# A change to a kernel

A Trainium2 kernel in raw Bass. Each change is traced through the code before it is run; then its result is given, and at the end why.

## The inputs

From the reference program:

~~~python
D_MODEL = 1024
BATCH = 1
SEQ = 2048
DEPTH = 2
DEC_BATCH = 8
DEC_SEQ = 4
PAST_LEN = 4096
PAGE_SIZE = 128
HEAD_DIM = 128
H_A = 4
H_B = 4
H_C = 4
H_D = 4
W_A = H_A * HEAD_DIM
W_B = H_B * HEAD_DIM
W_C = H_C * HEAD_DIM
W_D = H_D * HEAD_DIM
CONV_W = 4
CHUNK = 64
Q_BLOCK = 128
D_BRANCHES = ((128, 1), (512, 4), (2048, 16))
D_WIN_MAX = 2048
RET_DECAY_EXP0 = 5.0
ALIBI_MAX_BIAS = 8.0
FORGET_BIAS_INIT = 3.0
EPS = 1e-6
N_EVEN = (DEPTH + 1) // 2
N_ODD = DEPTH // 2
EVEN_SPLITS = (W_A, W_A, W_A, W_A, H_A, H_A, W_B, W_B, W_B, W_B)
ODD_SPLITS = (W_C, W_C, W_C, W_C, H_C, W_D, W_D, W_D, W_D)
EVEN_IN = 4 * W_A + 2 * H_A + 4 * W_B
ODD_IN = 4 * W_C + H_C + 4 * W_D
kernel_name = 'hybrid_deltanet_retention_fox_dilated_step'
F32 = jnp.float32
~~~

The reference program's inputs, by name, type and shape:

~~~text
x_prompt: float32 [1, 2048, 1024]
x_sample: float32 [8, 4, 1024]
cache_fox_k: float32 [320, 1, 128, 4, 128]
cache_fox_v: float32 [320, 1, 128, 4, 128]
cache_fox_logf: float32 [320, 1, 128, 4]
page_table: int32 [8, 32]
cache_win_k: float32 [1, 8, 2048, 4, 128]
cache_win_v: float32 [1, 8, 2048, 4, 128]
state_delta: float32 [1, 8, 4, 128, 128]
state_delta_conv: float32 [1, 8, 3, 1536]
state_ret: float32 [1, 8, 4, 128, 128]
norm_even: float32 [1, 1024]
w_in_even: float32 [1, 1024, 4104]
conv_w: float32 [1, 4, 1536]
a_log: float32 [1, 4]
dt_bias: float32 [1, 4]
a_norm: float32 [1, 128]
b_norm: float32 [1, 512]
w_out_even: float32 [1, 1024, 1024]
norm_odd: float32 [1, 1024]
w_in_odd: float32 [1, 1024, 4100]
c_q_norm: float32 [1, 128]
c_k_norm: float32 [1, 128]
f_bias: float32 [1, 4]
d_q_norm: float32 [1, 128]
d_k_norm: float32 [1, 128]
w_out_odd: float32 [1, 1024, 1024]
~~~

## The kernel

This version passes the check below. Parts that the changes do not touch are left out, as marked.

~~~python
from contextlib import ExitStack
import numpy as np
import concourse.bass as bass
from concourse import mybir
from concourse.alu_op_type import AluOpType as ALU
F32 = mybir.dt.float32
I32 = mybir.dt.int32
ACT = mybir.ActivationFunctionType
X = mybir.AxisListType.X
P = 128
D_MODEL = 1024
KT = D_MODEL // P
T = 2048
TILES = T // P
B = 8
L = 4
# ... lines 17 to 21 left out
HD = H * P
G = 4
PAGE = 128
NPG = 32
NPHYS = 320
WBUF = 2048
WT = 7
# ... lines 29 to 36 left out
def shape_constants():
# ... lines 38 to 61 left out
    c["page_reset"] = np.broadcast_to((np.arange(H * NPG) % NPG != 0)[None, :], (P, H * NPG))
# ... lines 63 to 89 left out
    for h in range(H):
# ... lines 91 to 95 left out
        ds = s[None, :] - s[:, None]
        ret[h, :TS, 258:290] = np.where(same & (ds >= 0), np.exp(np.maximum(ds, 0) * lg[h]) * SCALE, 0)
# ... lines 98 to 101 left out
    reset[0, 0:T:P] = 0
    reset[0, T::L] = 0
    return {"c_pack": pack, "c_window": window, "c_ret": ret, "c_reset": reset}, names
RET = 324
def window_rows():
    g = np.arange(96)[:, None] * 16 + np.arange(4)[None, :]
    return np.concatenate([g.reshape(-1), np.arange(1536, 2048)])
def repeat(ap, axis, n):
    ap = ap.unsqueeze(axis)
    shape = list(ap.shape)
    shape[axis] = n
    return ap.broadcast_to(shape)
def clear(nc, sems):
    with nc.Block() as block:
        @block.gpsimd
        def _(pool):
            for s in sems[0::5]:
                pool.sem_clear(s)
        @block.vector
        def _(dve):
            for s in sems[1::5]:
                dve.sem_clear(s)
        @block.scalar
        def _(act):
            for s in sems[2::5]:
                act.sem_clear(s)
        @block.sync
        def _(sp):
            for s in sems[3::5]:
                sp.sem_clear(s)
        @block.tensor
        def _(pe):
            for s in sems[4::5]:
                pe.sem_clear(s)
class Chip:
    pass
def load_tokens(nc, k, io):
# ... lines 139 to 148 stand in the diff
                   (k.g_odd, io.norm_odd[0].rearrange("(k p) -> p k", p=P)),
                   (k.b_norm, io.b_norm[0].rearrange("(k p) -> p k", p=P)),
                   (k.vec[:, 0:1], io.a_norm[0].unsqueeze(1)), (k.vec[:, 1:2], io.c_q_norm[0].unsqueeze(1)),
                   (k.vec[:, 2:3], io.c_k_norm[0].unsqueeze(1)), (k.vec[:, 3:4], io.d_q_norm[0].unsqueeze(1)),
                   (k.vec[:, 4:5], io.d_k_norm[0].unsqueeze(1)),
                   (k.small[32:36, 0:1], io.a_log[0].unsqueeze(1)), (k.small[32:36, 1:2], io.dt_bias[0].unsqueeze(1)),
                   (k.small[0:4, 2:3], io.f_bias[0].unsqueeze(1)),
                   (k.pages, io.page_table.rearrange("b n -> (b n)").unsqueeze(0))]
        @block.sync
        def _(sp):
            sp.dma_start(k.pack, io.c_pack).then_inc(const_loaded, 16)
# ... lines 160 to 170 stand in the diff
        @block.tensor
        def _(pe):
            pe.wait_ge(const_loaded, 16)
            pe.wait_ge(rows_loaded, 32)
            for j in range(12):
                last = pe.transpose(k.ps[2][:, j * 28:(j + 1) * 28], conv_rows[:, j * P:(j + 1) * P], k.c("ident")[0:28, 0:28])
# ... lines 177 to 189 stand in the diff
        def _(dve):
            dve.wait_ge(rows_turned, 1)
            dve.tensor_copy(k.conv_cols.rearrange("p a b -> p (a b)"), k.ps[2][:, 0:336]).then_inc(rows_copied, 1)
            for t in range(TILES + 1):
                n = P if t < TILES else TS
                dve.wait_ge(x_turned, 2 * t + 1)
                dve.tensor_copy(k.xT[:, 0:4, t * P:t * P + n],
                                k.ps[0].rearrange("p (j n) -> p j n", j=4)[:, :, 0:n]).then_inc(left_copied, 1)
        @block.scalar
        def _(act):
            for t in range(TILES + 1):
                n = P if t < TILES else TS
                act.wait_ge(x_turned, 2 * t + 2)
                act.copy(k.xT[:, 4:8, t * P:t * P + n],
                         k.ps[1].rearrange("p (j n) -> p j n", j=4)[:, :, 0:n]).then_inc(right_copied, 1)
    clear(nc, [const_loaded, vec_loaded, *x_loaded, rows_loaded, rows_turned, rows_copied, x_turned, left_copied, right_copied])
def token_norms(nc, k, io):
    with ExitStack() as c:
        sem = lambda n: c.enter_context(nc.semaphore(n))
        squared, added, summed, logged, rooted = sem("squared"), sem("added"), sem("summed"), sem("logged_x"), sem("rooted")
        w_loaded, w_scaled = sem("w_loaded_first"), sem("w_scaled_first")
        load_weights, scale_weights = head_weights(k, io, "A", 0, w_loaded, w_scaled)
        sq = c.enter_context(nc.sbuf_tensor("sq", [P, 2, NT], F32))
        total = c.enter_context(nc.sbuf_tensor("sq_total", [P, NT], F32))
        block = c.enter_context(nc.Block())
        @block.sync
        def _(sp):
            load_weights(sp)
        @block.gpsimd
        def _(pool):
            scale_weights(pool)
        @block.scalar
        def _(act):
            for j in range(KT):
                if j >= 2:
                    act.wait_ge(added, j - 1)
                act.activation(sq[:, j % 2, :], k.xT[:, j, :], ACT.Square).then_inc(squared, 1)
            act.wait_ge(summed, 1)
            for n in range(NC):
                act.activation(total[:, n * CH:(n + 1) * CH], k.ps[n][:, 0:CH], ACT.Ln, bias=k.eps,
                               scale=1.0 / D_MODEL).then_inc(logged, 1)
# ... lines 231 to 248 left out
def row_gates_even(nc, k, io):
    with ExitStack() as c:
        sem = lambda n: c.enter_context(nc.semaphore(n))
# ... lines 252 to 254 left out
        turned, cols_ready, stored = sem("gates_turned"), sem("gate_cols"), sem("g_stored")
        w = c.enter_context(nc.sbuf_tensor("gw", [P, KT, 36], F32))
        rows = c.enter_context(nc.sbuf_tensor("rows", [36, NT], F32))
        tmp = c.enter_context(nc.sbuf_tensor("rtmp", [36, NT], F32))
        tmp2 = c.enter_context(nc.sbuf_tensor("rtmp2", [36, NT], F32))
        reset = c.enter_context(nc.sbuf_tensor("reset", [36, NT], F32))
# ... lines 261 to 263 left out
        def _(sp):
# ... lines 265 to 270 left out
            sp.dma_start(io.scr_g, rows[HI, :]).then_inc(stored, 16)
            sp.wait_ge(stored, 16)
        @block.vector
        def _(dve):
# ... lines 275 to 293 left out
            for half in range(2):
                dve.wait_ge(turned, half + 1)
# ... lines 296 to 311 left out
        def _(pe):
# ... lines 313 to 321 left out
            for half in range(2):
# ... lines 323 to 327 left out
                last.then_inc(turned, 1)
    clear(nc, [w_loaded, w_zero, w_scaled, row_ready, row_taken, a_step, d_step, turned, cols_ready, stored])
def head_weights(k, io, branch, col, w_loaded, w_scaled):
# ... lines 331 to 334 left out
    def sync(sp):
        for m in range(4):
            sp.dma_start(k.w[:, :, m * P:(m + 1) * P], wv[:, :, bass.ds(col + offs[m], P)]).then_inc(w_loaded, 16)
# ... lines 338 to 342 left out
def project_head(nc, k, io, c, branch, h, dst):
    sem = lambda n: c.enter_context(nc.semaphore(f"{n}_{branch}"))
# ... lines 345 to 358 left out
    def vector(dve, at):
        m, n = divmod(at, NC)
        dve.wait_ge(proj_ready, at + 1)
        for out, a, b in dst(m, n):
            r = k.rstd[:, n * CH + a:n * CH + b]
            src = k.ps[at % 2][:, a:b]
            if len(out.shape) == 3:
                r = r.rearrange("p (x y) -> p x y", y=L)
                src = src.rearrange("p (x y) -> p x y", y=L)
            last = dve.tensor_tensor(out, src, r, ALU.mult)
# ... lines 369 to 372 left out
def feature_sums(pe, k, src):
    for n in range(NC):
        last = pe.matmul(k.ps[SUMS + n][:, 0:CH], k.c("ones"), src[:, n * CH:(n + 1) * CH], start=True, stop=True)
# ... lines 376 to 378 left out
        self.eng, self.sem, self.n = eng, sem, 0
# ... lines 380 to 383 left out
def head_A(nc, k, io, h):
    with ExitStack() as c:
        sbuf = lambda n, s: c.enter_context(nc.sbuf_tensor(n, s, F32))[:]
        sem = lambda n: c.enter_context(nc.semaphore(n))
# ... lines 388 to 424 left out
        def _(sp):
            sp.dma_start(g_row, io.scr_g[bass.ds(h, 1), :].broadcast_to([P, NT])).then_inc(s["g_loaded"], 16)
            sp.wait_ge(s["conv_out"], 1)
            for m in range(3):
                col = bass.ds(h * P + m * HD, P)
# ... lines 430 to 433 left out
            sp.dma_start(S0, io.state_delta[0, :, bass.ds(h, 1), :, :].rearrange("b o k v -> k (b o) v")).then_inc(s["s_loaded"], 16)
# ... lines 435 to 437 left out
            sp.dma_start(io.out_delta_prompt[0, 0, bass.ds(h, 1)].rearrange("o k v -> (o k) v"), S[:, TILES % 2, :]).then_inc(s["out_stored"], 16)
            sp.wait_ge(s["sn_kept"], 1)
            sp.dma_start(io.out_delta_sample[0, :, bass.ds(h, 1), :, :].rearrange("b o k v -> k (b o) v"), S0).then_inc(s["out_stored"], 16)
            for i in range(2):
                sp.wait_ge(s["post_ready"], i + 1)
                sp.dma_start(io.scr_o[bass.ds(h, 1)].rearrange("o p n -> (o p) n")[:, parts[i]], O[:, parts[i]]).then_inc(s["out_stored"], 16)
# ... lines 444 to 448 left out
        def _(pe):
# ... lines 450 to 490 left out
            for gi, (t0, ng, w) in enumerate(groups):
# ... lines 492 to 509 left out
                def turn(bank, src):
                    if gi == 0 and src == 2:
                        pe.wait_ge(s["silu_done"], 3)
                    for i in range(ng):
                        last = pe.transpose(k.ps[bank][0:w, hs[i]], Q[:, src, tok[i]], k.c("ident"))
                    last.then_inc(s["rows_turned"], 1)
                def products(todo, by_act=False):
                    nonlocal used, used_s, step
                    for h2, half in enumerate(halves):
# ... lines 519 to 523 left out
                        for bank, lhs, rhs in todo:
                            for i in half:
                                dst = place(bank, h2)[0:w, (i - half.start) * w:(i - half.start + 1) * w]
                                if rhs is None:
                                    last = pe.transpose(dst, lhs[0:w, sl[i]], idn)
                                else:
                                    last = pe.matmul(dst, lhs[0:w, sl[i]], rhs[0:w, sl[i]], start=True, stop=True)
# ... lines 531 to 591 left out
        def _(dve):
            d = Order(dve, s["dve_order"])
            for m in range(3):
                dve.memset(raw[:, m, 0:3], 0.0)
                last = dve.tensor_copy(raw[:, m, 3 + T:].rearrange("p (b r) -> p b r", r=7)[:, :, 0:3],
                                       k.conv_cols[:, bass.ds(h + m * H, 1), 0:24].rearrange("p o (b r) -> p (o b) r", r=3))
            d.after(last)
            cw = k.cw_head
            for m in range(3):
                last = dve.tensor_copy(cw[:, m, :], k.conv_cols[:, bass.ds(h + m * H, 1), 24:28].rearrange("p o r -> p (o r)"))
            d.after(last)
            d.after(dve.tensor_copy(hcol[:, 0:2, :], k.gate_cols[:, :, bass.ds(h, 1), :].rearrange("p u o t -> p u (o t)")))
# ... lines 604 to 609 left out
            def convolve(m, taps):
# ... lines 611 to 613 left out
                for j in taps:
                    for out, src in pieces:
                        if j == 0:
                            last = dve.tensor_scalar(out, src(0), cw[:, m, 0:1], None, ALU.mult)
                        else:
                            last = dve.scalar_tensor_tensor(out, src(j), cw[:, m, j:j + 1], out, ALU.mult, ALU.add)
# ... lines 620 to 663 left out
            for gi, (t0, ng, w) in enumerate(groups):
# ... lines 665 to 671 left out
                row = g_row[0:w, t0:t0 + ng * w].rearrange("p (g n) -> p g n", g=ng)
# ... lines 673 to 675 left out
                d.after(dve.tensor_tensor(v3(X0), row, gcol, ALU.subtract))
# ... lines 677 to 719 left out
                cp = lambda dst, bank: (lambda h2, half: dve.tensor_copy(part(dst, half), made(bank, h2, half)))
                plus = lambda dst, src, bank: (lambda h2, half: dve.tensor_tensor(part(dst, half), part(src, half), made(bank, h2, half), ALU.add))
                times = lambda dst, src, m: (lambda h2, half: dve.tensor_tensor(part(dst, half), part(src, half), hmask(m, half), ALU.mult))
# ... lines 723 to 766 left out
        def _(act):
            a = Order(act, s["act_order"])
            for b in (h, h + H):
                for dst, src in ((io.out_win_k_sample, io.cache_win_k), (io.out_win_v_sample, io.cache_win_v)):
                    act.dma_start(dst[0, bass.ds(b, 1), 0:WBUF - L].rearrange("b (g r) h d -> (b g) (r h d)", g=28),
                                  src[0, bass.ds(b, 1), L:WBUF].rearrange("b (g r) h d -> (b g) (r h d)", g=28)).then_inc(k.windows_shifted, 16)
# ... lines 773 to 799 left out
            def copy_product(dst, scale=1.0):
                nonlocal made
                for h2 in range(2):
                    made += 1
                    act.wait_ge(s["product"], made)
                    act.activation(dst[:, h2 * 2 * P:(h2 + 1) * 2 * P], place(5, h2), ACT.Copy, scale=scale).then_inc(s["operand_s"], 1)
            def keep_u(tile):
                act.wait_ge(s["u_made"], tile + 1)
                act.copy(u, u_bank).then_inc(s["u_kept"], 1)
            def keep_o(tile):
                act.wait_ge(s["o_made"], tile + 1)
                act.copy(O[:, tile * P:(tile + 1) * P], o_bank).then_inc(s["o_kept"], 1)
# ... lines 812 to 817 left out
            for gi, (t0, ng, w) in enumerate(groups):
# ... lines 819 to 833 left out
                else:
# ... lines 835 to 837 left out
                    for dst in (None, N2, N4, N, None, NTr, None, NTr, None, NTr, None):
                        if dst is None:
                            made += 2
                        else:
                            copy_product(dst)
# ... lines 843 to 859 left out
            act.copy(u[0:TS, :], k.ps[0][0:TS, 0:P]).then_inc(s["u_kept"], 1)
            act.wait_ge(s["o_made"], TILES + 1)
            act.copy(O[:, T:NT], k.ps[1][:, 0:TS]).then_inc(s["o_kept"], 1)
# ... lines 863 to 867 left out
    clear(nc, w_sems + list(s.values()))
def head_B(nc, k, io, h):
    with ExitStack() as c:
        sbuf = lambda n, s: c.enter_context(nc.sbuf_tensor(n, s, F32))[:]
        sem = lambda n: c.enter_context(nc.semaphore(n))
# ... lines 873 to 894 left out
        def _(sp):
            sp.dma_start(ret, io.c_ret[bass.ds(h, 1)].rearrange("o p n -> (o p) n")).then_inc(s["ret_loaded"], 16)
            sp.dma_start(R0, io.state_ret[0, :, bass.ds(h, 1), :, :].rearrange("b o k v -> k (b o) v")).then_inc(s["r0_loaded"], 16)
# ... lines 898 to 900 left out
            sp.dma_start(io.out_ret_prompt[0, 0, bass.ds(h, 1)].rearrange("o k v -> (o k) v"), R[:, TILES % 2, :]).then_inc(s["stored_b"], 16)
            sp.wait_ge(s["rn_kept"], 1)
            sp.dma_start(io.out_ret_sample[0, :, bass.ds(h, 1), :, :].rearrange("b o k v -> k (b o) v"), R0).then_inc(s["stored_b"], 16)
            for i in range(2):
                sp.wait_ge(s["post_b"], i + 1)
                sp.dma_start(io.scr_o[bass.ds(h + H, 1)].rearrange("o p n -> (o p) n")[:, parts[i]], O[:, parts[i]]).then_inc(s["stored_b"], 16)
# ... lines 907 to 982 left out
        def _(dve):
            d = Order(dve, s["order_b"])
            dve.memset(R[:, 0, :], 0.0)
            dve.tensor_copy(bn, k.b_norm[:, bass.ds(h, 1)])
# ... lines 987 to 1043 left out
        def _(act):
# ... lines 1045 to 1055 left out
            for tile in range(TILES + 1):
                n = P if tile < TILES else TS
                act.wait_ge(s["o_made"], tile + 1)
                act.copy(O[:, tile * P:tile * P + n], k.ps[6 + tile % 2][:, 0:n]).then_inc(s["o_kept_b"], 1)
# ... lines 1060 to 1072 left out
    clear(nc, w_sems + list(s.values()))
def output_projection(nc, k, io, layer):
    with ExitStack() as c:
        sem = lambda n: c.enter_context(nc.semaphore(f"{n}_{layer}"))
        wout = c.enter_context(nc.sbuf_tensor(f"wout{layer}", [P, KT, D_MODEL], F32))[:]
# ... lines 1078 to 1083 left out
        sq, total = [c.enter_context(nc.sbuf_tensor(f"{n}{layer}", [P, w, CH], F32))[:] for n, w in (("osq", 2), ("ototal", NC))]
# ... lines 1085 to 1140 left out
        def _(act):
            def log_sums(n):
                act.wait_ge(sq_summed, n + 1)
                act.activation(total[:, n, :], k.ps[4 + n % 2][:, 0:CH], ACT.Ln, bias=k.eps, scale=1.0 / D_MODEL).then_inc(logged, 1)
# ... lines 1145 to 1164 left out
def row_gates_odd(nc, k, io):
    with ExitStack() as c:
        sem = lambda n: c.enter_context(nc.semaphore(n))
# ... lines 1168 to 1170 left out
        turned, cols_ready, stored = sem("f_turned"), sem("f_cols"), sem("f_stored")
        w = c.enter_context(nc.sbuf_tensor("fw", [P, KT, 4], F32))
        rows = c.enter_context(nc.sbuf_tensor("frows", [4, NT], F32))
        tmp = c.enter_context(nc.sbuf_tensor("ftmp", [4, NT], F32))
        one = c.enter_context(nc.sbuf_tensor("fones", [4, T], F32))
        block = c.enter_context(nc.Block())
        @block.sync
        def _(sp):
            sp.dma_start(w[:, :, :], io.w_in_odd[0].rearrange("(k p) c -> p k c", p=P)[:, :, 2048:2052]).then_inc(w_loaded, 16)
            sp.wait_ge(d_step, 4)
            sp.dma_start(io.scr_f, tmp[:, 0:T]).then_inc(stored, 16)
            sp.wait_ge(cols_ready, 1)
            sp.dma_start(io.out_fox_logf_prompt[0, 0].rearrange("(t p) h -> p t h", p=P), k.logf_cols[:, 0:TILES, :]).then_inc(stored, 16)
            sp.dma_start(io.out_fox_logf_sample.rearrange("b o l h -> (b o l) h"), k.logf_cols[0:TS, TILES, :]).then_inc(stored, 16)
            sp.wait_ge(stored, 48)
        @block.vector
        def _(dve):
# ... lines 1188 to 1202 left out
            dve.wait_ge(turned, 1)
# ... lines 1204 to 1213 left out
        def _(pe):
# ... lines 1215 to 1227 left out
            last.then_inc(turned, 1)
    clear(nc, [w_loaded, w_scaled, row_ready, row_taken, a_step, d_step, turned, cols_ready, stored])
def head_attention(nc, k, io, h, branch):
    with ExitStack() as c:
        sbuf = lambda n, s: c.enter_context(nc.sbuf_tensor(f"{n}{branch}", s, F32))[:]
        sem = lambda n: c.enter_context(nc.semaphore(f"{n}_{branch}"))
# ... lines 1234 to 1250 left out
        names = ["bias_loaded", "sq_done", "ss_done", "ln_done", "root_done", "normed", "gate_done", "kv_turned", "kv_kept",
                 "scores_made", "scores_kept", "max_ready", "exp_done", "wt_made", "wt_kept_v", "wt_kept_s", "o_made",
                 "recip_ready", "otok_ready", "o_turned", "o_done", "stored", "order", "gain_ready"]
# ... lines 1254 to 1265 left out
        def _(sp):
            src = io.scr_f[bass.ds(h, 1), :].broadcast_to([P, T]) if fox else io.c_window[bass.ds(h, 1)].rearrange("o p n -> (o p) n")
            sp.dma_start(bias, src).then_inc(s["bias_loaded"], 16)
# ... lines 1269 to 1272 left out
            for dst, ap in ((kout, ktok), (vout, vtok)):
                sp.dma_start(dst[:, bass.ds(h, 1), :].rearrange("(t p) o d -> p t (o d)", p=P), ap[:, 0:TILES, :]).then_inc(s["stored"], 16)
            if fox:
                for dst, ap in ((ks, ktok), (vs, vtok)):
                    sp.dma_start(dst[:, bass.ds(h, 1), :].rearrange("t o d -> t (o d)"), ap[0:TS, TILES, :]).then_inc(s["stored"], 16)
            else:
                for dst, ap in ((io.out_win_k_sample, ktok), (io.out_win_v_sample, vtok)):
                    for b in range(B):
                        sp.dma_start(dst[0, b, WBUF - L:WBUF, bass.ds(h, 1), :].rearrange("l o d -> l (o d)"), ap[b * L:(b + 1) * L, TILES, :]).then_inc(s["stored"], 16)
            sp.wait_ge(s["o_done"], TILES)
            sp.dma_start(io.scr_o[bass.ds(h + (0 if fox else H), 1)].rearrange("o p n -> (o p) n")[:, 0:T], O[:, 0:T]).then_inc(s["stored"], 16)
            sp.wait_ge(s["stored"], 16 * (2 + (2 if fox else 2 * B) + 1))
# ... lines 1285 to 1365 left out
        def _(dve):
# ... lines 1367 to 1369 left out
            for at in range(PROJ):
# ... lines 1371 to 1375 left out
                if at >= 3 * NC:
# ... lines 1377 to 1379 left out
                    for which, dst in ((0, ktok), (1, vtok)):
                        dve.wait_ge(s["kv_turned"], 2 * g + which + 1)
                        dve.tensor_copy(dst[0:w, 4 * g:4 * g + n, :], k.ps[5 + which][0:w, 0:n * P].rearrange("p (t d) -> p t d", t=n)).then_inc(s["kv_kept"], 1)
# ... lines 1383 to 1385 left out
            for which, src in ((0, Q[:, 0, T:NT]), (1, Q[:, 1, T:NT]), (2, Q[:, 3, T:NT])):
                dve.tensor_copy(keep[:, which, bass.ds(h, 1), :].rearrange("p o t -> p (o t)"), src)
            dve.tensor_copy((k.foxv if fox else k.winv)[:, bass.ds(h, 1), :].rearrange("t o d -> t (o d)"), vtok[0:TS, TILES, :])
# ... lines 1389 to 1427 left out
        def _(act):
# ... lines 1429 to 1444 left out
            for i in range(TILES):
                if i + 1 < TILES:
                    soft(i + 1)
                for ch in range(2, n_chunks[i]):
# ... lines 1449 to 1451 left out
                    act.copy(wt[:, at % 2, 0:n], k.ps[4 + at % 2][:, 0:n]).then_inc(s["wt_kept_s"], 1)
    clear(nc, w_sems + list(s.values()))
def sample_new_scores(nc, k, io):
    with ExitStack() as c:
        sem = lambda n: c.enter_context(nc.semaphore(n))
        prefix, dot, negated, centred = sem("new_prefix"), sem("new_dot"), sem("new_negated"), sem("new_centred")
        col = c.enter_context(nc.sbuf_tensor("newcol", [TS, H], F32))[:]
# ... lines 1459 to 1461 left out
            pe.matmul(k.ps[0][0:TS, 0:H], k.c("s_prefix")[0:TS, :], k.logf_cols[0:TS, TILES, :], start=True, stop=True).then_inc(prefix, 1)
            for f, keep in enumerate((k.foxs, k.wins)):
                for hh in range(H):
                    last = pe.matmul(k.ps[1 + f][0:TS, hh * TS:(hh + 1) * TS], keep[:, 1, hh, :], keep[:, 0, hh, :], start=True, stop=True)
                last.then_inc(dot, 1)
        @block.vector
        def _(dve):
            dve.memset(k.sc_all[:, :, :], -BIG)
            dve.memset(k.qpad[:, :, :, :], 0.0)
            dve.wait_ge(prefix, 1)
            dve.tensor_scalar(col, k.ps[0][0:TS, 0:H], -1.0, None, ALU.mult).then_inc(negated, 1)
            dve.wait_ge(dot, 2)
            dve.wait_ge(negated, 1)
            dve.tensor_tensor(k.snew[:, 0], k.ps[1][0:TS, 0:P].rearrange("p (h t) -> p h t", h=H), repeat(col, 2, TS), ALU.add).then_inc(centred, 1)
            dve.wait_ge(centred, 1)
            dve.tensor_tensor(k.snew[:, 0], k.snew[:, 0], repeat(k.c("s_bias")[0:TS, :], 1, H), ALU.add)
            dve.tensor_tensor(k.snew[:, 1], k.ps[2][0:TS, 0:P].rearrange("p (h t) -> p h t", h=H),
                              k.c("s_window")[0:TS, :].rearrange("p (h t) -> p h t", h=H), ALU.add)
    clear(nc, [prefix, dot, negated, centred])
def sample_attention(nc, k, io, b):
    with ExitStack() as c:
        sbuf = lambda n, s: c.enter_context(nc.sbuf_tensor(n, s, F32))[:]
        sem = lambda n: c.enter_context(nc.semaphore(n))
        RING = 4
        ITEMS = NPG + WT
        GR = 4 * H
        GROUPS = -(-ITEMS // G)
        FOX_GROUPS = NPG // G
        kring, kt = sbuf("kring", [P, RING, HD]), sbuf("kt", [P, 2, H, G * P])
        srow = sbuf("srow", [GR, 2, G * P])
        vwin = sbuf("vwin", [P, WT, HD])
        vslot = [k.big[:, i * HD:(i + 1) * HD] for i in range(28)] + [k.rstd[:, i * HD:(i + 1) * HD] for i in range(4)]
        pr = sbuf("pr", [P, NPG + 1 + WT + 1, GR])
        lfp = sbuf("lfp", [NPG, PAGE * H])
        lft, pre, later, fbias = [sbuf(n, [P, H * NPG]) for n in ("lft", "pre", "later", "fbias")]
        mx, sm, mrow, mdiag, rs = sbuf("mx", [P, 2, GR]), sbuf("sm", [P, 2, GR]), sbuf("mrow", [GR, 2]), sbuf("mdiag", [GR, 2, GR]), sbuf("rs", [P, 2, GR])
        ov, res = srow, sbuf("res", [P, 2, GR])
# ... lines 1499 to 1505 stand in the diff
        s = {n: sem(n) for n in names}
        block = c.enter_context(nc.Block())
        sc = k.sc_all
        kf, vf = io.cache_fox_k.rearrange("n o t h d -> n t (o h d)"), io.cache_fox_v.rearrange("n o t h d -> n t (o h d)")
        lf = io.cache_fox_logf.rearrange("n o t h -> n (o t h)")
        kw, vw = (a[0].rearrange("b r h d -> b r (h d)") for a in (io.cache_win_k, io.cache_win_v))
        by_act = lambda p: p % 2 == 1 or p >= 36
        kept_by = lambda p: ("kt_kept_s" if by_act(p) else "kt_kept_v", sum(by_act(x) == by_act(p) for x in range(p + 1)))
        in_group = lambda g: min(G, ITEMS - G * g)
        parts = (slice(0, NPG + 1), slice(NPG + 1, NPG + 2 + WT))
        scores_at = (k.ps[4], k.ps[5][:, 0:WT * GR])
        small = (k.ps[6], k.ps[7])
        def window_tile(src, i):
            if i < 3:
                return src[bass.ds(b, 1), 512 * i:512 * (i + 1), :].rearrange("o (g r) c -> (o g) r c", r=16)[:, 0:4, :]
            return src[bass.ds(b, 1), 1536 + P * (i - 3):1536 + P * (i - 2), :].rearrange("o r c -> (o r) c")
        def page_of(eng, p):
            return eng.value_load(k.pages[0:1, bass.ds(b * NPG + p, 1)], min_val=0, max_val=NPHYS - 1)
        @block.sync
        def _(sp):
            for p in range(ITEMS):
                if p >= RING:
                    sp.wait_ge(s["k_turned"], p - RING + 1)
# ... lines 1529 to 1535 stand in the diff
        def _(pe):
            def turn_keys(p):
                pe.wait_ge(k_loaded[p % RING], 16 * (p // RING + 1))
                if p >= 2:
                    name, count = kept_by(p - 2)
                    pe.wait_ge(s[name], count)
                for hh in range(H):
                    last = pe.transpose(k.ps[p % 2][:, hh * P:(hh + 1) * P], kring[:, p % RING, hh * P:(hh + 1) * P], k.c("ident"))
                last.then_inc(s["k_turned"], 1)
            def score(g):
                for p in range(G * g, G * g + in_group(g)):
                    name, count = kept_by(p)
                    pe.wait_ge(s[name], count)
                if g == 0:
                    pe.wait_ge(s["q_ready"], 1)
                if g >= 2:
                    pe.wait_ge(s["rows_kept"], g - 1)
                n = in_group(g) * P
                for hh in range(H):
                    last = pe.matmul(k.ps[2 + g % 2][0:GR, 0:n], k.qpad[:, int(g >= FOX_GROUPS), hh, :], kt[:, g % 2, hh, 0:n],
                                     start=(hh == 0), stop=(hh == H - 1))
                last.then_inc(s["rows_made"], 1)
            def turn_scores(g):
                pe.wait_ge(s["rows_kept"], g + 1)
                f = int(g >= FOX_GROUPS)
                for i in range(in_group(g)):
                    at = GR * (G * g + i - NPG * f)
                    last = pe.transpose(scores_at[f][:, at:at + GR], srow[:, g % 2, i * P:(i + 1) * P], k.c("ident")[0:GR, 0:GR])
                last.then_inc(s["scores_turned"], 1)
            def turn_maxima(f):
                pe.wait_ge(s["max_cols"], f + 1)
                pe.transpose(small[f][0:GR, 0:P], mx[:, f, :], k.c("ident")).then_inc(s["max_turned"], 1)
            def spread_maxima(f):
                pe.wait_ge(s["max_diag"], f + 1)
                pe.matmul(small[f][:, P:P + GR], k.c("ones")[0:GR, :], mdiag[:, f, :], start=True, stop=True).then_inc(s["max_made"], 1)
            def output(f):
                pe.wait_ge(s["sums_ready"], f + 1)
                pe.matmul(k.ps[2 + f][:, 0:GR], k.c("ones"), sm[:, f, :], start=True, stop=True).then_inc(s["sums_made"], 1)
                pe.wait_ge(s["ov_ready"], f + 1)
                for hh in range(H):
                    last = pe.matmul(k.ps[4 + f][:, 0:GR], ov[:, f, hh * P:(hh + 1) * P], k.c("ident")[0:GR, 0:GR],
                                     start=(hh == 0), stop=(hh == H - 1))
                last.then_inc(s["ot_made"], 1)
            for p in range(ITEMS):
                turn_keys(p)
                if p % G == 1 and p > G:
                    score(p // G - 1)
# ... lines 1583 to 1589 stand in the diff
                if p == NPG + 4:
                    pe.wait_ge(s["later_ready"], 1)
                    pe.matmul(k.ps[7][:, 0:P], k.c("later"), lft, start=True, stop=False)
                    pe.matmul(k.ps[7][:, 0:P], k.c("ones"), later, start=False, stop=True).then_inc(s["fbias_made"], 1)
            score(GROUPS - 1)
            turn_scores(GROUPS - 2)
            turn_maxima(0)
            turn_scores(GROUPS - 1)
            spread_maxima(0)
            pe.wait_ge(s["exp_done"], 1)
            for p in range(NPG):
                if p % VG == 0:
                    pe.wait_ge(v_loaded[p // VG], 16 * VG)
                pe.matmul(k.ps[0][0:GR, :], pr[:, p, :], vslot[p], start=(p == 0), stop=False)
                if p == 6:
                    turn_maxima(1)
                if p == 12:
                    spread_maxima(1)
            pe.matmul(k.ps[0][0:GR, :], pr[0:TS, NPG, :], k.foxv.rearrange("t h d -> t (h d)"), start=False, stop=True).then_inc(s["pv_made"], 1)
            pe.wait_ge(s["exp_done"], 2)
            pe.wait_ge(s["vw_loaded"], 16 * WT)
            for i in range(WT):
                pe.matmul(k.ps[1][0:GR, :], pr[:, NPG + 1 + i, :], vwin[:, i, :], start=(i == 0), stop=False)
            pe.matmul(k.ps[1][0:GR, :], pr[0:TS, NPG + 1 + WT, :], k.winv.rearrange("t h d -> t (h d)"), start=False, stop=True).then_inc(s["pv_made"], 1)
            output(0)
            output(1)
        def take_keys(eng, copy, p, kept):
            g = p // G
            eng.wait_ge(s["k_turned"], p + 1)
            if g >= 2 and p % G < 2:
                eng.wait_ge(s["rows_made"], g - 1)
            copy(kt[:, g % 2, :, (p % G) * P:(p % G + 1) * P], k.ps[p % 2].rearrange("p (h t) -> p h t", h=H)).then_inc(s[kept], 1)
        @block.vector
        def _(dve):
            d = Order(dve, s["order"])
            for f, keep in enumerate((k.foxs, k.wins)):
                for hh in range(H):
                    last = dve.tensor_copy(k.qpad[:, f, hh, L * hh:L * hh + L], keep[:, 0, hh, bass.ds(b * L, L)])
            last.then_inc(s["q_ready"], 1)
            for f, blk in ((0, NPG), (1, NPG + 1 + WT)):
                dve.tensor_copy(sc[0:TS, blk, :].rearrange("p (h q) -> p h q", h=H), k.snew[:, f, :, bass.ds(b * L, L)])
            for p in range(ITEMS):
                if not by_act(p):
                    take_keys(dve, dve.tensor_copy, p, "kt_kept_v")
# ... lines 1634 to 1637 left out
            dve.tensor_tensor(later.rearrange("p (h n) -> p h n", h=H), repeat(p3[:, :, NPG - 1], 2, NPG), p3, ALU.subtract).then_inc(s["later_ready"], 1)
# ... lines 1639 to 1644 left out
                d.after(dve.tensor_reduce(mrow[:, f:f + 1], small[f][0:GR, 0:P], X, ALU.max))
                dve.tensor_scalar(mdiag[:, f, :], k.c("ident")[0:GR, 0:GR], mrow[:, f:f + 1], None, ALU.mult).then_inc(s["max_diag"], 1)
                dve.wait_ge(s["max_made"], f + 1)
                n = parts[f].stop - parts[f].start
                dve.tensor_tensor(pr[:, parts[f], :], sc[:, parts[f], :], repeat(small[f][:, P:P + GR], 1, n), ALU.subtract).then_inc(s["shifted"], 1)
            def sums(f):
                dve.wait_ge(s["exp_done"], f + 1)
                dve.tensor_reduce(sm[:, f, :], pr[:, parts[f], :].rearrange("p n g -> p g n"), X, ALU.add).then_inc(s["sums_ready"], 1)
            dve.wait_ge(s["scores_turned"], FOX_GROUPS)
            d.after(dve.tensor_tensor(sc[:, 0:NPG, :].rearrange("p n (h q) -> p n h q", h=H), scores_at[0].rearrange("p (n h q) -> p n h q", n=NPG, h=H),
                                      repeat(fbias.rearrange("p (h n) -> p n h", h=H), 3, L), ALU.add))
            maxima(0)
            shift(0)
            dve.wait_ge(s["scores_turned"], GROUPS)
            d.after(dve.tensor_tensor(sc[:, NPG + 1:NPG + 1 + WT, :], scores_at[1].rearrange("p (n g) -> p n g", n=WT),
                                      k.c("window_past").rearrange("p (n g) -> p n g", n=WT), ALU.add))
            maxima(1)
            shift(1)
            sums(0)
            sums(1)
            for f in range(2):
                dve.wait_ge(s["pv_made"], f + 1)
                dve.tensor_tensor(ov[:, f, :], k.ps[f][0:GR, :], k.c("head_cols")[0:GR, :], ALU.mult).then_inc(s["ov_ready"], 1)
            for f, keep in enumerate((k.foxs, k.wins)):
                dve.wait_ge(s["sums_made"], f + 1)
                d.after(dve.reciprocal(rs[:, f, :], k.ps[2 + f][:, 0:GR]))
                dve.wait_ge(s["ot_made"], f + 1)
                d.after(dve.tensor_tensor(res[:, f, :], k.ps[4 + f][:, 0:GR], rs[:, f, :], ALU.mult))
                dve.tensor_tensor(k.osample[:, f * H:(f + 1) * H, bass.ds(b * L, L)], res[:, f, :].rearrange("p (h q) -> p h q", h=H),
                                  keep[:, 2, :, bass.ds(b * L, L)], ALU.mult)
        @block.scalar
        def _(act):
            def take_scores(g):
                act.wait_ge(s["rows_made"], g + 1)
                if g >= 2:
                    act.wait_ge(s["scores_turned"], g - 1)
                n = in_group(g) * P
# ... lines 1682 to 1698 stand in the diff
                act.wait_ge(s["shifted"], f + 1)
                act.activation(pr[:, parts[f], :], pr[:, parts[f], :], ACT.Exp).then_inc(s["exp_done"], 1)
    clear(nc, k_loaded + v_loaded + list(s.values()))
def store_sample_heads(nc, k, io):
    with nc.semaphore("sample_stored") as stored:
        with nc.Block() as block:
            @block.sync
            def _(sp):
                sp.dma_start(io.scr_o[:, :, T:NT].rearrange("k p n -> p k n"), k.osample).then_inc(stored, 16)
                sp.wait_ge(stored, 16)
        clear(nc, [stored])
# ... lines 1710 to 1717 stand in the diff
            for t in range(TILES + 1):
                n = P if t < TILES else TS
                for half, taken in ((0, left), (1, right)):
                    if t >= 2:
                        pe.wait_ge(taken, t - 1)
                    for j in range(4):
                        last = pe.transpose(k.ps[half + 2 * (t % 2)][0:n, j * P:(j + 1) * P], k.xT[:, 4 * half + j, t * P:t * P + n], k.c("ident"))
                    last.then_inc(turned, 1)
        @block.vector
        def _(dve):
# ... lines 1728 to 1744 stand in the diff
                n = P if t < TILES else TS
# ... lines 1746 to 1754 stand in the diff
        k = Chip()
        width = io.c_pack.shape[1]
        k.xT, k.rstd = sb("xT", [P, KT, NT]), sb("rstd", [P, NT])
        k.pack = sb("pack", [P, width])
        k.c = lambda n: k.pack[:, const_names[n][0]:const_names[n][0] + const_names[n][1]]
        k.big = sb("big", [P, 4 * NT + KT * 4 * P + NT])
        k.qkvz = k.big[:, 0:4 * NT].rearrange("p (m n) -> p m n", m=4)
        k.w = k.big[:, 4 * NT:4 * NT + KT * 4 * P].rearrange("p (k n) -> p k n", k=KT)
        k.qd = k.big[:, 4 * NT + KT * 4 * P:]
        k.conv_cols, k.cw_head = sb("conv_cols", [P, 12, 28]), sb("cw_head", [P, 3, 4])
        k.gate_cols, k.logf_cols = sb("gate_cols", [P, 2, H, TILES + 1]), sb("logf_cols", [P, TILES + 1, H])
        k.g_even, k.g_odd, k.b_norm = sb("g_even", [P, KT]), sb("g_odd", [P, KT]), sb("b_norm", [P, H])
        k.vec, k.small, k.pages = sb("vec", [P, 5]), sb("small", [36, 4]), sb("pages", [1, B * NPG], I32)
        k.eps, k.one, k.zero = sb("eps", [P, 1]), sb("one", [P, 1]), sb("zero", [P, 324])
        k.ps4 = c.enter_context(nc.psum_tensor("ps0123", [P, 4 * 512], F32))[:]
        k.ps = [k.ps4[:, i * 512:(i + 1) * 512] for i in range(4)]
        k.ps += [c.enter_context(nc.psum_tensor(f"ps{i}", [P, 512], F32))[:] for i in range(4, 8)]
        with nc.semaphore("windows_shifted") as windows_shifted:
            k.windows_shifted = windows_shifted
            with nc.Block() as block:
                @block.vector
                def _(dve):
                    dve.memset(k.eps, EPS)
                    dve.memset(k.one, 1.0)
                    dve.memset(k.zero, 0.0)
                    dve.memset(k.small, 0.0)
            with nc.allow_non_contiguous_dma(reason="a few thousand single words, once"):
                load_tokens(nc, k, io)
            token_norms(nc, k, io)
            row_gates_even(nc, k, io)
            if stop > 1:
                with nc.Fori(0, H) as h:
                    head_A(nc, k, io, h)
            if stop > 2:
                with nc.Fori(0, H) as h:
                    head_B(nc, k, io, h)
            if stop > 3:
# ... lines 1792 to 1802 left out
            if stop > 6:
                k.qpad = sb("qpad", [P, 2, H, 4 * H])
                k.sc_all = sb("sc_all", [P, NPG + 1 + WT + 1, 4 * H])
# ... lines 1806 to 1819 left out
_OUTS = [("y_prompt", (1, T, D_MODEL)), ("y_sample", (B, L, D_MODEL)),
# ... lines 1821 to 1881 left out
def declare(nc, inputs):
# ... lines 1883 to 1892 left out
    tensors["scr_f"] = nc.dram_tensor("scr_f", (H, T), F32).ap()
# ... lines 1894 to 1903 left out
~~~

## The check

Each version is built for the chip and then run in the instruction-level simulator with its race detector on. The run must end, and the outputs must be finite and agree with the reference within bounds. A version can fail by a data race, a semaphore race, a deadlock, NaN or inf, wrong values, a read of memory that it has not written, or a refusal by the build. The simulator fills memory that was never written with NaN and refuses most reads of bytes that still belong to an earlier tile.

## Change 1, to the kernel above

~~~diff
--- before.py
+++ after.py
@@ -139,10 +139,11 @@
     with ExitStack() as c:
         sem = lambda n: c.enter_context(nc.semaphore(n))
         const_loaded, vec_loaded = sem("const_loaded"), sem("vec_loaded")
-        x_loaded = [sem("x_loaded0"), sem("x_loaded1")]
+        SLOTS = 4
+        x_loaded = [sem(f"x_loaded{i}") for i in range(SLOTS)]
         rows_loaded, rows_turned, rows_copied = sem("rows_loaded"), sem("rows_turned"), sem("rows_copied")
         x_turned, left_copied, right_copied = sem("x_turned"), sem("left_copied"), sem("right_copied")
-        xrow = c.enter_context(nc.sbuf_tensor("xrow", [P, 2, D_MODEL], F32))
+        xrow = c.enter_context(nc.sbuf_tensor("xrow", [P, SLOTS, D_MODEL], F32))
         conv_rows = c.enter_context(nc.sbuf_tensor("conv_rows", [28, 3 * HD], F32))
         block = c.enter_context(nc.Block())
         vectors = [(k.g_even, io.norm_even[0].rearrange("(k p) -> p k", p=P)),
@@ -160,11 +161,11 @@
             sp.dma_start(conv_rows[0:24, :], io.state_delta_conv[0].rearrange("b r c -> (b r) c")).then_inc(rows_loaded, 16)
             sp.dma_start(conv_rows[24:28, :], io.conv_w[0]).then_inc(rows_loaded, 16)
             for t in range(TILES + 1):
-                if t >= 2:
-                    sp.wait_ge(x_turned, 2 * (t - 1))
+                if t >= SLOTS:
+                    sp.wait_ge(x_turned, 2 * (t - SLOTS + 1))
                 src = io.x_prompt[0, t * P:(t + 1) * P, :] if t < TILES else io.x_sample.rearrange("b l d -> (b l) d")
                 n = P if t < TILES else TS
-                sp.dma_start(xrow[0:n, t % 2, :], src).then_inc(x_loaded[t % 2], 16)
+                sp.dma_start(xrow[0:n, t % SLOTS, :], src).then_inc(x_loaded[t % SLOTS], 16)
             for dst, src in vectors:
                 sp.dma_start(dst, src).then_inc(vec_loaded, 16)
             sp.wait_ge(vec_loaded, 16 * len(vectors))
@@ -177,13 +178,13 @@
             last.then_inc(rows_turned, 1)
             for t in range(TILES + 1):
                 n = P if t < TILES else TS
-                pe.wait_ge(x_loaded[t % 2], 16 * (t // 2 + 1))
+                pe.wait_ge(x_loaded[t % SLOTS], 16 * (t // SLOTS + 1))
                 for half, copied in ((0, left_copied), (1, right_copied)):
                     if t >= 1:
                         pe.wait_ge(copied, t)
                     for j in range(4):
                         kk = 4 * half + j
-                        last = pe.transpose(k.ps[half][:, j * P:j * P + n], xrow[0:n, t % 2, kk * P:(kk + 1) * P],
+                        last = pe.transpose(k.ps[half][:, j * P:j * P + n], xrow[0:n, t % SLOTS, kk * P:(kk + 1) * P],
                                             k.c("ident")[0:n, 0:n])
                     last.then_inc(x_turned, 1)
         @block.vector
@@ -1499,7 +1500,7 @@
         k_loaded = [sem(f"k_loaded{i}") for i in range(RING)]
         VG = 8
         v_loaded = [sem(f"v_loaded{i}") for i in range(NPG // VG)]
-        names = ["vw_loaded", "lf_loaded", "k_turned", "kt_kept_v", "kt_kept_s", "rows_made", "rows_kept",
+        names = ["vw_loaded", "lf_loaded", "lf_loaded_s", "k_turned", "kt_kept_v", "kt_kept_s", "rows_made", "rows_kept",
                  "scores_turned", "q_ready", "lf_turned", "later_ready", "fbias_made", "max_cols", "max_turned",
                  "max_diag", "max_made", "shifted", "exp_done", "sums_ready", "sums_made", "pv_made", "ov_ready", "ot_made",
                  "order"]
@@ -1529,7 +1530,8 @@
                 if p < NPG:
                     page = page_of(sp, p)
                     sp.dma_start(kring[:, p % RING, :], kf[bass.ds(page, 1)].rearrange("o t c -> (o t) c")).then_inc(k_loaded[p % RING], 16)
-                    sp.dma_start(lfp[p:p + 1, :], lf[bass.ds(page, 1), :]).then_inc(s["lf_loaded"], 16)
+                    if p % 2 == 0:
+                        sp.dma_start(lfp[p:p + 1, :], lf[bass.ds(page, 1), :]).then_inc(s["lf_loaded"], 16)
                 else:
                     sp.dma_start(kring[:, p % RING, :], window_tile(kw, p - NPG)).then_inc(k_loaded[p % RING], 16)
         @block.tensor
@@ -1583,7 +1585,8 @@
                 if p % G == 3 and p > G:
                     turn_scores(p // G - 1)
                 if p == NPG + 2:
-                    pe.wait_ge(s["lf_loaded"], 16 * NPG)
+                    pe.wait_ge(s["lf_loaded"], 16 * NPG // 2)
+                    pe.wait_ge(s["lf_loaded_s"], 16 * NPG // 2)
                     for hh in range(H):
                         last = pe.transpose(k.ps[6][:, hh * NPG:(hh + 1) * NPG], lfp.rearrange("p (t h) -> p h t", h=H)[:, hh, :], k.c("ident")[0:NPG, 0:NPG])
                     last.then_inc(s["lf_turned"], 1)
@@ -1682,17 +1685,20 @@
                 act.copy(srow[:, g % 2, 0:n], k.ps[2 + g % 2][0:GR, 0:n]).then_inc(s["rows_kept"], 1)
             def values(p):
                 if p < NPG:
-                    act.dma_start(vslot[p], vf[bass.ds(page_of(act, p), 1)].rearrange("o t c -> (o t) c")).then_inc(v_loaded[p // VG], 16)
+                    page = page_of(act, p)
+                    act.dma_start(vslot[p], vf[bass.ds(page, 1)].rearrange("o t c -> (o t) c")).then_inc(v_loaded[p // VG], 16)
+                    if p % 2:
+                        act.dma_start(lfp[p:p + 1, :], lf[bass.ds(page, 1), :]).then_inc(s["lf_loaded_s"], 16)
                 else:
                     act.dma_start(vwin[:, p - NPG, :], window_tile(vw, p - NPG)).then_inc(s["vw_loaded"], 16)
             for p in range(ITEMS):
                 if by_act(p):
                     take_keys(act, act.copy, p, "kt_kept_s")
-                if p >= RING:
-                    values(p - RING)
+                if p >= 2:
+                    values(p - 2)
                 if p % G == 1 and p > G:
                     take_scores(p // G - 1)
-            for p in range(ITEMS - RING, ITEMS):
+            for p in range(ITEMS - 2, ITEMS):
                 values(p)
             take_scores(GROUPS - 1)
             for f in range(2):
@@ -1710,8 +1716,9 @@
 def write_tokens(nc, k, io):
     with ExitStack() as c:
         sem = lambda n: c.enter_context(nc.semaphore(n))
-        turned, left, right, stored = sem("y_turned"), sem("y_left"), sem("y_right"), [sem("y_stored0"), sem("y_stored1")]
-        row = c.enter_context(nc.sbuf_tensor("yrow", [P, 2, D_MODEL], F32))
+        SLOTS = 4
+        turned, left, right, stored = sem("y_turned"), sem("y_left"), sem("y_right"), [sem(f"y_stored{i}") for i in range(SLOTS)]
+        row = c.enter_context(nc.sbuf_tensor("yrow", [P, SLOTS, D_MODEL], F32))
         block = c.enter_context(nc.Block())
         @block.tensor
         def _(pe):
@@ -1728,17 +1735,17 @@
             for t in range(TILES + 1):
                 n = P if t < TILES else TS
                 dve.wait_ge(turned, 2 * t + 1)
-                if t >= 2:
-                    dve.wait_ge(stored[t % 2], 16 * (t // 2))
-                dve.tensor_copy(row[0:n, t % 2, 0:512], k.ps[2 * (t % 2)][0:n, :]).then_inc(left, 1)
+                if t >= SLOTS:
+                    dve.wait_ge(stored[t % SLOTS], 16 * (t // SLOTS))
+                dve.tensor_copy(row[0:n, t % SLOTS, 0:512], k.ps[2 * (t % 2)][0:n, :]).then_inc(left, 1)
         @block.scalar
         def _(act):
             for t in range(TILES + 1):
                 n = P if t < TILES else TS
                 act.wait_ge(turned, 2 * t + 2)
-                if t >= 2:
-                    act.wait_ge(stored[t % 2], 16 * (t // 2))
-                act.copy(row[0:n, t % 2, 512:1024], k.ps[1 + 2 * (t % 2)][0:n, :]).then_inc(right, 1)
+                if t >= SLOTS:
+                    act.wait_ge(stored[t % SLOTS], 16 * (t // SLOTS))
+                act.copy(row[0:n, t % SLOTS, 512:1024], k.ps[1 + 2 * (t % 2)][0:n, :]).then_inc(right, 1)
         @block.sync
         def _(sp):
             for t in range(TILES + 1):
@@ -1746,9 +1753,9 @@
                 sp.wait_ge(left, t + 1)
                 sp.wait_ge(right, t + 1)
                 dst = io.out_y_prompt[0, t * P:t * P + n, :] if t < TILES else io.out_y_sample.rearrange("b l d -> (b l) d")
-                sp.dma_start(dst, row[0:n, t % 2, :]).then_inc(stored[t % 2], 16)
-            sp.wait_ge(stored[0], 16 * 9)
-            sp.wait_ge(stored[1], 16 * 8)
+                sp.dma_start(dst, row[0:n, t % SLOTS, :]).then_inc(stored[t % SLOTS], 16)
+            for i in range(SLOTS):
+                sp.wait_ge(stored[i], 16 * len(range(i, TILES + 1, SLOTS)))
 def build(nc, io, const_names, stop=99):
     with ExitStack() as c:
         sb = lambda n, s, dt=F32: c.enter_context(nc.sbuf_tensor(n, s, dt))[:]
~~~

### Trace

1. The diff, in order.
 - `load_tokens`, top: `SLOTS = 4`; `x_loaded` grows from two semaphores to four; `xrow` grows from [128, 2, 1024] to [128, 4, 1024] fp32.
 - `load_tokens`, sync: the slot index becomes `t % SLOTS` and the reuse wait becomes `x_turned >= 2 * (t - SLOTS + 1)`.
 - `load_tokens`, tensor: the wait is on `x_loaded[t % SLOTS]` and the transpose reads that slot.
 - `sample_attention`: a new name `lf_loaded_s`; sync loads only even rows of `lfp`; tensor waits on both semaphores; scalar loads odd rows in `values`, and `values` runs two items behind instead of `RING`.
 - `write_tokens`: `yrow` with four slots, four `stored` semaphores, new reuse waits and a new final wait loop.

2. Loading side, slots by hand. `TILES + 1` is 17, so t runs 0 to 16.
 - t = 0..3 go to slots 0..3 with no wait.
 - t = 4 waits `x_turned >= 2`. Tensor increments once per half, so 2 means both halves of tile 0 were transposed out of slot 0.
 - t = 9 (slot 1) waits for 12, which is tiles 0 to 5 done; tile 5 was the last user of slot 1.
 - t = 16 (slot 0) waits for 26, tiles 0 to 12; tile 12 used slot 0.
 The increment sits on the last transpose of each half, and the Trainium skill (TensorE) says matmuls complete in program order, so the three earlier transposes of the half are done too.

3. Can `x_loaded` be met by the wrong DMA? The Trainium skill (DMA) warns that two DMAs in flight on one semaphore can fill a count early. Slot 0's second DMA issues only after tile 0 was turned, which followed tensor's wait for 16 on `x_loaded[0]`. So one DMA at a time is in flight per semaphore. Tensor's waits are 16 at t = 0, 32 at t = 4, 48 at t = 9 and 80 at t = 16. Slot 0 gets tiles 0, 4, 8, 12, 16, which is 80. `clear(... *x_loaded ...)` expands the list, so the two new semaphores are cleared after the block.

4. Is any part of `xrow` read unwritten? Tile 16 writes and reads only `0:n` with n = 32, and the identity is cut to 32 by 32. Banks 0 and 1 and their `copied` waits are as before. The read is covered.

5. Space at load time. Visible tensors: `xT` 66560 bytes, `big` 57984, `rstd` 8320, other residents about 4.3 KB, then `xrow` 16384 and `conv_rows` 6144. That is near 160 KB plus the width of `pack`, which the printed lines do not give. The growth is 8 KiB, and `token_norms` alone takes `sq` 16640 and `total` 8320 over the same residents, more than the new 22528. It fits.

6. Page scores. Row p of `lfp` comes from sync for even p, from scalar for odd p: `if p % 2 == 0` against `if p % 2`. Over 0..31 that is 16 rows each, disjoint and complete. Tensor waits `16 * NPG // 2` = 512 // 2 = 256 on each semaphore. Sixteen DMAs at 16 make exactly 256, so each wait is for the whole sum and no partial count can stand in for a missing row. `s = {n: sem(n) for n in names}` creates the new one, and `list(s.values())` clears it.

7. Does the wait on scalar's rows close a cycle? Tensor waits at p = 34 (`NPG + 2`). Scalar must have issued `values(31)`.
 - With the new lag it is issued at scalar's p = 33.
 - Before it, scalar runs `take_keys` for 33: it needs `k_turned >= 34`, raised by `turn_keys(33)`, earlier in tensor's stream. As g = 8 and 33 % 4 = 1, it needs `rows_made >= 7`, raised by `score(6)` at tensor's p = 29.
 - `take_scores(6)` at scalar's p = 29 needs `rows_made >= 7`, from that same `score(6)`, and `scores_turned >= 5`; `turn_scores(4)` ran at p = 23.
 - `values(31)` comes before `take_scores(7)` in the p = 33 trip.
 A lag of four would have put row 31 at p = 35, whose `take_keys` waits on `k_turned >= 36`, behind the blocked tensor. The lag of two avoids that.

8. What must tensor pass before p = 34? `score(7)` at p = 33 needs items 28 to 31 kept, two by vector and two by scalar. Scalar's p = 31 `take_keys` needs `k_turned >= 32`. `turn_keys(34)` needs item 32 kept, by vector, which needs `k_turned >= 33` and `rows_made >= 7`. `score(7)` also needs `rows_kept >= 6`, from `take_scores(5)` at scalar's p = 25. All lie earlier. Sync at p = 34 waits `k_turned >= 31`, so the key for 34 loads. No ring of waits forms.

9. Later consumers: tensor at p = 36 waits `later_ready` from vector. Vector's last key item is 34, needing `k_turned >= 35`, raised before the p = 34 wait. The lines around the vector wait for `lf_turned` are left out, but its new producers do not depend on them.

10. Coverage and the earlier V loads. The loop issues 0..36 and the tail `range(37, 39)` issues 37 and 38: 39 items, as `ITEMS` = 32 + 7. `v_loaded[i]` still gets eight DMAs, `vw_loaded` seven. Is a V slot overwritten too early? `vslot` has 32 distinct slots, each written once per call, and within the printed part of the block only the output matmuls read them, after `v_loaded`. The start of the block follows the previous block's end, whatever the lag. The four slots in `k.rstd` are the same case.

11. New operand on scalar: `lfp[p:p + 1, :]` is a one-row SBUF destination from a DRAM row with no cast, a plain copy that the Trainium skill allows from the ACT queue. `page` is read from scalar's own `value_load` and used twice, as sync does with its own. Next call's `lfp` writes come after this block, whose tensor had waited for both semaphores.

12. Output side. t = 4 on vector waits `stored[0] >= 16`: tile 0 stored. t = 16 waits `stored[0] >= 64`, tiles 0, 4, 8, 12. Scalar writes columns 512 to 1023 under the same waits. The store of tile t waits `left` and `right >= t + 1`, and each slot has one store in flight. PSUM indices stay `2 * (t % 2)`, matching tensor's `half + 2 * (t % 2)` and its `taken >= t - 1` waits. The final waits are 80, 64, 64, 64, from `len(range(i, 17, 4))` = 5, 4, 4, 4.

13. Space for `yrow`: 16384 bytes. `sample_attention` holds `kring` 8192, `kt` 16384 and `vwin` 14336 at a time when `xT` and `big` are alive as well, so the output block asks for much less.

14. Weighing. No fault was found. The riskiest new access is tensor's read of the odd rows of `lfp`; `pe.wait_ge(s["lf_loaded_s"], 16 * NPG // 2)` closes it, and `values(p - 2)` keeps that wait from hanging. The remaining risk lies in builder limits not printed. The forecast is that the version passes.

Verdict before the run: it passes the check (chance of passing: 93 in 100).

### Result

The version passed the check.

## Why change 1 passed

A near version deadlocked:

~~~text
DeadlockException: Deadlock detected!
simulate(): machine quiescent with 18 timeline(s) still parked — deadlock:
  Core 0: ACT waits for PE, PE waits for ACT.
  The program has branches, so an instruction said to be still to come may never run.
  Core 0: ACT is stuck at I-9520 (TensorCopy, kernel.py:1624): k_turned (Sem160) is 35 and must be >= 36. PE I-
~~~

From that version to this one:

~~~diff
--- before.py
+++ after.py
@@ -1695,9 +1695,9 @@
                 if by_act(p):
                     take_keys(act, act.copy, p, "kt_kept_s")
-                if p >= RING:
-                    values(p - RING)
+                if p >= 2:
+                    values(p - 2)
                 if p % G == 1 and p > G:
                     take_scores(p // G - 1)
-            for p in range(ITEMS - RING, ITEMS):
+            for p in range(ITEMS - 2, ITEMS):
                 values(p)
             take_scores(GROUPS - 1)
~~~

The easiest place to break is the new pair of waits in tensor's stream at `p == NPG + 2`, that is p = 34. `pe.wait_ge(s["lf_loaded_s"], 16 * NPG // 2)` asks for 256, so all 16 odd rows of `lfp` must be issued by scalar, the last being row 31. Scalar runs its own list in order, and `take_keys` stands ahead of `values` in each trip where `by_act(p)` holds.

With `values(p - 2)`, row 31 is issued in scalar's p = 33 trip. Its `take_keys` needs `k_turned >= 34`, raised by `turn_keys(33)` before tensor reaches the wait. `values(31)` also precedes `take_scores(7)`.

The near version had `values(p - RING)` with `RING = 4`, putting row 31 in the p = 35 trip, behind a `take_keys` that waits for 36. Tensor raises 36 only in `turn_keys(35)`, after the p = 34 wait. The message shows exactly this: ACT stuck with `k_turned` 35, needing `>= 36`, and ACT and PE waiting on each other. The PE instruction is cut off, but the code leaves only the `lf_loaded_s` wait: `k_turned` 35 means `turn_keys(34)` is done, and with row 31 not issued that semaphore cannot pass 240.

The rule comes from the code: a wait must not depend on an increment queued behind something that needs the waiter to go on. The remaining counts agree: 256 on each `lfp` semaphore, and 80, 64, 64, 64 for `stored`. Behaviour on the chip: not run.

The trace in hindsight. The forecast was right. Step 7 decided it: it placed row 31 at scalar's p = 33 and predicted that a lag of four would block on `k_turned >= 36`, the value in the near version's message.

Step 5 is false in "about 4.3 KB": the printed small residents add to 4652 bytes. The conclusion stands, since `token_norms` takes 24960 bytes against 22528 over the same residents.

Step 9 rested on left-out vector lines around `lf_turned`, and step 10 on an unprinted rule that a block starts after the previous one ends. The pass settles, for the simulator, the space left open by the unknown width of `pack`, and shows no race or hang in those places.

To carry over. When part of a load moves to another engine's in-order queue, find the trip that issues the last row and check that every wait ahead of it there is met before the consumer blocks on that row.
